# Staging buffer for gated attention outputs of the leading units in the hybrid attention kernel

A Trainium2 kernel in Tile, reviewed for correctness before it was run.

## The reference

~~~python
import jax, jax.numpy as jnp
from jax import lax
import numpy as np
D_MODEL = 1024
BATCH = 1
SEQ = 128
DEPTH = 1
DEC_BATCH = 1
DEC_SEQ = 1024
PAST_LEN = 128
GRID_W = 64
HEAD_DIM = 64
N_HEADS_A = 8
N_KV_A = 2
N_HEADS_B = 8
N_KV_B = 2
WIDTH_A = N_HEADS_A * HEAD_DIM
WIDTH_B = N_HEADS_B * HEAD_DIM
MIX_WIDTH = WIDTH_A + WIDTH_B
KV_W_A = N_KV_A * HEAD_DIM
KV_W_B = N_KV_B * HEAD_DIM
SPLIT_SIZES = (WIDTH_A, KV_W_A, KV_W_A, WIDTH_A, WIDTH_B, KV_W_B, KV_W_B, WIDTH_B)
SPLIT_IDX = tuple(int(v) for v in np.cumsum(SPLIT_SIZES)[:-1])
IN_WIDTH = int(sum(SPLIT_SIZES))
Q_BLOCK = 128
WINDOW = 128
ROPE_THETA = 10000.0
EPS = 1e-6
NEG_INF = -1e30
kernel_name = "hybrid_parallel_gqa_window_diffusion_step"
def rmsnorm(x, gain):
    xf = x.astype(jnp.float32)
    y = xf * lax.rsqrt(jnp.mean(xf * xf, axis=-1, keepdims=True) + EPS)
    return (y * gain.astype(jnp.float32)).astype(x.dtype)
def modulation(cond, w_mod, b_mod):
    m = (jax.nn.silu(cond) @ w_mod + b_mod)[..., None, :]
    shift, scale, gate = jnp.split(m, 3, axis=-1)
    return shift, scale, gate
def axial_rope(n_tokens):
    rows = n_tokens // GRID_W
    row = jnp.repeat(jnp.arange(rows, dtype=jnp.float32), GRID_W)
    col = jnp.tile(jnp.arange(GRID_W, dtype=jnp.float32), rows)
    n_freq = HEAD_DIM // 4
    inv = ROPE_THETA ** (-jnp.arange(n_freq, dtype=jnp.float32) / n_freq)
    ar = row[:, None] * inv[None, :]
    ac = col[:, None] * inv[None, :]
    ang = jnp.concatenate([ar, ar, ac, ac], axis=-1)
    return jnp.cos(ang)[:, None, :], jnp.sin(ang)[:, None, :]
def apply_rope(x, cos, sin):
    xf = x.astype(jnp.float32)
    r1, r2, c1, c2 = jnp.split(xf, 4, axis=-1)
    rot = jnp.concatenate([-r2, r1, -c2, c1], axis=-1)
    return (xf * cos + rot * sin).astype(x.dtype)
def project(h, w_in, qn_a, kn_a, qn_b, kn_b):
    b, t, _ = h.shape
    p = h @ w_in
    q_a, k_a, v_a, g_a, q_b, k_b, v_b, g_b = jnp.split(p, SPLIT_IDX, axis=-1)
    q_a = rmsnorm(q_a.reshape(b, t, N_HEADS_A, HEAD_DIM), qn_a)
    k_a = rmsnorm(k_a.reshape(b, t, N_KV_A, HEAD_DIM), kn_a)
    v_a = v_a.reshape(b, t, N_KV_A, HEAD_DIM)
    q_b = rmsnorm(q_b.reshape(b, t, N_HEADS_B, HEAD_DIM), qn_b)
    k_b = rmsnorm(k_b.reshape(b, t, N_KV_B, HEAD_DIM), kn_b)
    v_b = v_b.reshape(b, t, N_KV_B, HEAD_DIM)
    return q_a, k_a, v_a, g_a, q_b, k_b, v_b, g_b
def sink_column(sink, kv, shape_prefix):
    s = sink.astype(jnp.float32).reshape(kv, -1)[:, :, None, None]
    return jnp.broadcast_to(s, shape_prefix + (1,))
def gqa_dense(q, k, v, sink=None):
    b, t, h, d = q.shape
    kv = k.shape[2]
    qg = q.reshape(b, t, kv, h // kv, d)
    s = jnp.einsum('btkgd,bskd->bkgts', qg, k).astype(jnp.float32) * (d ** -0.5)
    if sink is not None:
        s = jnp.concatenate([sink_column(sink, kv, s.shape[:-1]), s], axis=-1)
        p = jax.nn.softmax(s, axis=-1)[..., 1:]
    else:
        p = jax.nn.softmax(s, axis=-1)
    o = jnp.einsum('bkgts,bskd->btkgd', p.astype(v.dtype), v)
    return o.reshape(b, t, h * d)
def global_attn_latent(q, k_lat, v_lat, k_ctx, v_ctx):
    b, n, h, d = q.shape
    kv = k_lat.shape[2]
    g = h // kv
    k_all = jnp.concatenate([k_ctx, k_lat], axis=1)
    v_all = jnp.concatenate([v_ctx, v_lat], axis=1)
    nb = n // Q_BLOCK
    qb = q.reshape(b, nb, Q_BLOCK, kv, g, d).transpose(1, 0, 2, 3, 4, 5)
    def one_block(qblk):
        s = jnp.einsum('bqkgd,bskd->bkgqs', qblk, k_all).astype(jnp.float32) * (d ** -0.5)
        p = jax.nn.softmax(s, axis=-1).astype(v_all.dtype)
        return jnp.einsum('bkgqs,bskd->bqkgd', p, v_all)
    o = lax.map(one_block, qb)
    return o.transpose(1, 0, 2, 3, 4, 5).reshape(b, n, h * d)
def window_attn_latent(q, k_lat, v_lat, k_ctx, v_ctx, sink):
    b, n, h, d = q.shape
    kv = k_lat.shape[2]
    g = h // kv
    nb = n // Q_BLOCK
    pad = ((0, 0), (Q_BLOCK, Q_BLOCK), (0, 0), (0, 0))
    kp = jnp.pad(k_lat, pad).reshape(b, nb + 2, Q_BLOCK, kv, d)
    vp = jnp.pad(v_lat, pad).reshape(b, nb + 2, Q_BLOCK, kv, d)
    kband = jnp.concatenate([kp[:, :-2], kp[:, 1:-1], kp[:, 2:]], axis=2)
    vband = jnp.concatenate([vp[:, :-2], vp[:, 1:-1], vp[:, 2:]], axis=2)
    qb = q.reshape(b, nb, Q_BLOCK, kv, g, d)
    scale = d ** -0.5
    s_band = jnp.einsum('bnqkgd,bnskd->bnkgqs', qb, kband).astype(jnp.float32) * scale
    qpos = jnp.arange(Q_BLOCK)[:, None]
    kpos = jnp.arange(3 * Q_BLOCK)[None, :] - Q_BLOCK
    rel = kpos - qpos
    abs_j = (jnp.arange(nb) * Q_BLOCK)[:, None, None] + kpos[None]
    valid = (jnp.abs(rel)[None] <= WINDOW) & (abs_j >= 0) & (abs_j < n)
    s_band = jnp.where(valid[None, :, None, None], s_band, NEG_INF)
    s_ctx = jnp.einsum('bnqkgd,bskd->bnkgqs', qb, k_ctx).astype(jnp.float32) * scale
    n_ctx = k_ctx.shape[1]
    s = jnp.concatenate([sink_column(sink, kv, s_ctx.shape[:-1]), s_ctx, s_band], axis=-1)
    p = jax.nn.softmax(s, axis=-1).astype(v_lat.dtype)
    p_ctx = p[..., 1:1 + n_ctx]
    p_band = p[..., 1 + n_ctx:]
    o = (jnp.einsum('bnkgqs,bskd->bnqkgd', p_ctx, v_ctx)
         + jnp.einsum('bnkgqs,bnskd->bnqkgd', p_band, vband))
    return o.reshape(b, n, h * d)
def merge_out(o_a, g_a, o_b, g_b, w_out):
    return jnp.concatenate([o_a * jax.nn.silu(g_a), o_b * jax.nn.silu(g_b)], axis=-1) @ w_out
def setup_inputs(seed: int = 0) -> dict:
    key = jax.random.key(seed)
    ks = jax.random.split(key, 20)
    f32 = jnp.float32
    nrm = lambda k, shape, s: jax.random.normal(k, shape, f32) * s
    return {
        "x_prompt": nrm(ks[0], (BATCH, SEQ, D_MODEL), 1.0),
        "x_sample": nrm(ks[1], (DEC_BATCH, DEC_SEQ, D_MODEL), 1.0),
        "cache_k_a": nrm(ks[2], (DEC_BATCH, DEPTH, PAST_LEN, N_KV_A, HEAD_DIM), 1.0),
        "cache_v_a": nrm(ks[3], (DEC_BATCH, DEPTH, PAST_LEN, N_KV_A, HEAD_DIM), 1.0),
        "cache_k_b": nrm(ks[4], (DEC_BATCH, DEPTH, PAST_LEN, N_KV_B, HEAD_DIM), 1.0),
        "cache_v_b": nrm(ks[5], (DEC_BATCH, DEPTH, PAST_LEN, N_KV_B, HEAD_DIM), 1.0),
        "c": nrm(ks[6], (DEC_BATCH, D_MODEL), 1.0),
        "c_ctx": nrm(ks[7], (D_MODEL,), 1.0),
        "w_mod": nrm(ks[8], (DEPTH, D_MODEL, 3 * D_MODEL), 0.02),
        "b_mod": nrm(ks[9], (DEPTH, 3 * D_MODEL), 0.02),
        "norm_gain": 1.0 + nrm(ks[10], (DEPTH, D_MODEL), 0.02),
        "w_in": nrm(ks[11], (DEPTH, D_MODEL, IN_WIDTH), D_MODEL ** -0.5),
        "qn_a": 1.0 + nrm(ks[12], (DEPTH, HEAD_DIM), 0.02),
        "kn_a": 1.0 + nrm(ks[13], (DEPTH, HEAD_DIM), 0.02),
        "qn_b": 1.0 + nrm(ks[14], (DEPTH, HEAD_DIM), 0.02),
        "kn_b": 1.0 + nrm(ks[15], (DEPTH, HEAD_DIM), 0.02),
        "sink_b": nrm(ks[16], (DEPTH, N_HEADS_B), 0.5),
        "w_out": nrm(ks[17], (DEPTH, MIX_WIDTH, D_MODEL), MIX_WIDTH ** -0.5),
    }
def reference(x_prompt, x_sample, cache_k_a, cache_v_a, cache_k_b, cache_v_b, c, c_ctx,
              w_mod, b_mod, norm_gain, w_in, qn_a, kn_a, qn_b, kn_b, sink_b, w_out):
    n_lat = x_sample.shape[1]
    cos, sin = axial_rope(n_lat)
    xp = x_prompt
    xs = x_sample
    new_k_a, new_v_a, new_k_b, new_v_b = [], [], [], []
    for l in range(DEPTH):
        shift, scale, gate = modulation(c_ctx, w_mod[l], b_mod[l])
        h = rmsnorm(xp, norm_gain[l]) * (1.0 + scale) + shift
        q_a, k_a, v_a, g_a, q_b, k_b, v_b, g_b = project(h, w_in[l], qn_a[l], kn_a[l], qn_b[l], kn_b[l])
        o_a = gqa_dense(q_a, k_a, v_a)
        o_b = gqa_dense(q_b, k_b, v_b, sink_b[l])
        xp = xp + gate * merge_out(o_a, g_a, o_b, g_b, w_out[l])
        new_k_a.append(k_a)
        new_v_a.append(v_a)
        new_k_b.append(k_b)
        new_v_b.append(v_b)
        shift, scale, gate = modulation(c, w_mod[l], b_mod[l])
        h = rmsnorm(xs, norm_gain[l]) * (1.0 + scale) + shift
        q_a, k_a, v_a, g_a, q_b, k_b, v_b, g_b = project(h, w_in[l], qn_a[l], kn_a[l], qn_b[l], kn_b[l])
        q_a = apply_rope(q_a, cos, sin)
        k_a = apply_rope(k_a, cos, sin)
        q_b = apply_rope(q_b, cos, sin)
        k_b = apply_rope(k_b, cos, sin)
        o_a = global_attn_latent(q_a, k_a, v_a, cache_k_a[:, l], cache_v_a[:, l])
        o_b = window_attn_latent(q_b, k_b, v_b, cache_k_b[:, l], cache_v_b[:, l], sink_b[l])
        xs = xs + gate * merge_out(o_a, g_a, o_b, g_b, w_out[l])
    nk_a = jnp.stack(new_k_a, axis=1)
    nv_a = jnp.stack(new_v_a, axis=1)
    nk_b = jnp.stack(new_k_b, axis=1)
    nv_b = jnp.stack(new_v_b, axis=1)
    return (xp, xs, nk_a, nv_a, nk_b, nv_b)
_drawn_inputs = setup_inputs
def setup_inputs(seed=0):
    import zlib
    import numpy as np
    out = dict(_drawn_inputs(seed))
    spreads = {}
    factors = {'cache_k_a': 8.0,
     'cache_v_a': 8.0,
     'cache_k_b': 7.668,
     'cache_v_b': 6.31,
     'norm_gain': 3.059,
     'qn_a': 8.0,
     'kn_a': 2.791,
     'qn_b': 8.0,
     'kn_b': 3.039,
     'sink_b': 8.0}
    for name, (base, spread) in spreads.items():
        noise = np.random.default_rng([zlib.crc32(name.encode()), seed]).standard_normal(out[name].shape)
        drawn = base * np.exp(spread * noise) if base else spread * noise
        out[name] = __import__('jax').numpy.asarray(drawn.astype(out[name].dtype))
    for name, factor in factors.items():
        out[name] = (out[name] * factor).astype(out[name].dtype)
    return out
~~~

## The kernel before

This version deadlocked:

~~~text
DeadlockException: Deadlock detected!
  line 1236, in kernel: with _tile.TileContext(nc) as tc:
~~~

Parts that the change does not touch are left out, as marked.

~~~python
from contextlib import ExitStack
import numpy as np
import concourse.bass as bass
import concourse.tile as tile
from concourse import mybir
from concourse._compat import with_exitstack
F32 = mybir.dt.float32
F32R = mybir.dt.float32r
BF16 = mybir.dt.bfloat16
AF = mybir.ActivationFunctionType
ALU = mybir.AluOpType
AX = mybir.AxisListType
PSUM = bass.MemoryType.PSUM
DRAM = bass.MemoryType.DRAM
P = 128
D = 1024
KT = D // P
HD = 64
NT = 9
TOK = NT * P
NL = 8
GRID_W = 64
THETA = 10000.0
EPS = 1e-6
NEG = -1e30
CQ = {0: 0, 1: 1280}
CG = {0: 768, 1: 2048}
CKV = {0: 512, 1: 1792}
WRAW = 3
KS = (0, 1, 4, 5, 2, 3, 6, 7)
PL_DVE = (4,)
LAG = 3
LEAD = 4
LEADERS = 4
LIGHT = 4.2
PRE = 6
GAP = 5
NAT_AT = (0, 1, 2, 3)
MX_AT = (-4, -3, -2, -2, -1, 4, 5, 5, 7, 7, 8, 8)
MX_LEADER = (0, 0, 1, 1, 2, 2, 3, 3, 4, 4, 5, 5)
MX_END = 10
LEADER_END = 6
SPLIT_LAG = 2
WO_STEPS = ((0, 4, 4), (1, 5, 5), (2, 6), (3, 7), (4, 8, 6), (5, 9), (6, 11))
WO_MID = ((7, 4, 10), (8, 5), (9, 6), (10, 8))
WO_LAST = ((12, 10, 11), (13, 11, 14), (11, 19, 15), (14, 20), (15, 24))
TURN = 2
PUT_LOW = 2
QUERY_AT = (0, 2, 3, 6)
PAD = 2
SECOND_FROM = 5
WARM = (8, 4)
LOADLEAD = 5
OUTRATE = 2.5
PADRATE = 3
POOL_LO = ("gb",)
NOG = 5
PES = 3
GATE_LATE = 2
END_AT = (1, 4, 6, 9)
PROMPT_END = (2, 4, 5, 7)
QTS = 5
PROMPT_LEAD = 4
EX_AT = (2, 2, 5)
EX_TAIL = (1, 1, 3)
ROWS_AT = (1, 1, 4, 6)
ROWS_TAIL = (1, 1, 3, 4)
OUTTAIL = 4.0
KV_ORDER = [0] + list(range(1, NT))
GATE_AT = (3, 7)
QUERY_LAST = (0, 1, 2, 4)
CACHE_AT = 8
VC_AT = 6
ONES_AT = 14
KEY_AT = (1, 3, 4)
KEY_TURN = 3
KEYS = 3
AHEAD = 3
THIRDS = [(0, 512), (512, 768), (768, TOK)]
GROUP = (1, 2, 4)
def place(t):
    return (t - 1) % NT
def in_order(tc, engines=None):
    last = {}
    for ins in tc.nc.cur_bb.bb.instructions:
# ... lines 86 to 88 left out
        if e in last:
            tc.add_manual_dep(ins, last[e].name,
# ... lines 91 to 94 left out
def hybrid_step(ctx, tc, x_prompt, x_sample, cache_k_a, cache_v_a, cache_k_b, cache_v_b,
# ... lines 96 to 102 left out
    dram = ctx.enter_context(tc.tile_pool(name="dram", bufs=1, space=DRAM))
    q_dram = [[dram.tile([P, 1024], F32, name=f"qd{t}_{m}") for m in range(2)] for t in range(NT)]
    g_dram = dram.tile([16 * HD, TOK], F32, name="gd")
    gate_row = dram.tile([2, D], F32, name="gate_row")
    r_dram = [dram.tile([4, P], F32, name=f"rd{i}") for i in range(2 * NL)]
    klb_dram = dram.tile([P, 2, 12, P], F32, name="klbd")
    vb_dram = dram.tile([P, 20, 2, HD], F32, name="vbd")
    of_dram = {(t, g): dram.tile([P, 2, P], F32, name=f"ofd{t}_{g}") for t in range(1, NT) for g in range(2)}
# ... lines 111 to 118 left out
    ps = ctx.enter_context(tc.tile_pool(name="ps", bufs=1, space=PSUM))
    BANKS = {"A": 2, "B": 2, "C": 2, "D": 1, "E": 1}
    turn = {"mm": 0, "tr": 0}
    mm_tags = ["BAAB"]
    def bank(tag, name):
        return ps.tile([P, 512], F32, tag=tag, name=name, bufs=BANKS[tag])
# ... lines 125 to 130 left out
    cst = ctx.enter_context(tc.tile_pool(name="cst", bufs=1))
    ident_r = cst.tile([P, P], F32R, name="ident_r")
    few = ctx.enter_context(tc.tile_pool(name="few", bufs=1, side="right"))
    sink = few.tile([P, 8], F32, name="sink")
    nsink = few.tile([P, 8], F32, name="nsink")
    mhalf = few.tile([P, 8], F32, name="mhalf")
    nc.vector.memset(mhalf, -0.5)
    m_nat = [few.tile([P, 4], F32R, name=f"m_nat{i}") for i in range(2)]
    diag = few.tile([4, 4], F32, name="diag")
    few.tile([P, 8], F32, name="pad0")
    def rsqrt_mean(pool, ss, n, width, name):
        ms = pool.tile([P, width], F32, tag="ms", name=f"ms_{name}")
        nc.vector.tensor_scalar(ms, ss, 1.0 / n, EPS, op0=ALU.mult, op1=ALU.add)
        r = pool.tile([P, width], F32, tag="rs", name=f"rs_{name}")
# ... lines 145 to 147 left out
    hp = ctx.enter_context(tc.tile_pool(name="hT", bufs=1))
    h_tile = {}
    for i, (a, b) in enumerate(THIRDS):
        for lo in range(2):
            for c in range(0, KT, GROUP[i]):
                h_tile[lo, i, c] = hp.tile([P, GROUP[i], b - a], F32R, tag=f"h{lo}{i}{c}", name=f"h{lo}_{i}_{c}")
# ... lines 154 to 160 left out
    sm = p1.enter_context(tc.tile_pool(name="sm", bufs=1))
    gain4 = sm.tile([P, 4, HD], F32, name="gain4")
    gsw4 = sm.tile([P, 4, HD], F32, name="gsw4")
    a_mod = sm.tile([P, KT, 2], F32, name="a_mod")
    b_col = sm.tile([P, KT, 2], F32, name="b_col")
    silc = sm.tile([P, 16], F32, name="silc")
    sm.tile([P, 16], F32, name="pad1")
    wrp = p1.enter_context(tc.tile_pool(name="wr", bufs=WRAW))
    wp = p1.enter_context(tc.tile_pool(name="w", bufs=8))
    ax = p1.enter_context(tc.tile_pool(name="ax", bufs=1))
    class Weights:
# ... lines 172 to 174 left out
        def load(self):
# ... lines 176 to 179 left out
            raw = pool.tile([P, 512], F32, tag="raw", name=f"raw{self.tag}_{k}", bufs=bufs)
# ... lines 181 to 188 left out
        def split(self, eng=None):
            k = len(self.hi)
            h = wp.tile([P, 512], F32R, tag="whi", name=f"whi{self.tag}_{k}")
            l = wp.tile([P, 512], F32R, tag="wlo", name=f"wlo{self.tag}_{k}")
# ... lines 193 to 198 left out
    W_QA = Weights([(CQ[0], 512)], "qa")
    W_QB = Weights([(CQ[1], 512)], "qb")
    W_GA = Weights([(CG[0], 512)], "ga")
    W_KV = Weights([(CKV[0], 256), (CKV[1], 256)], "kv")
    W_GB = Weights([(CG[1], 512)], "gb")
# ... lines 204 to 253 left out
    FIRST = [1, 2, 3, 4, 5, 6]
    with tc.tile_pool(name="st", bufs=2, side="right") as st:
        ident = st.tile([P, P], F32, name="ident", bufs=1)
        nc.sync.dma_start(ident, k_ident)
        nc.vector.tensor_copy(ident_r, ident)
        ident_b = st.tile([P, P], BF16, name="ident_b", bufs=1)
        nc.vector.tensor_copy(ident_b, ident)
        nc.gpsimd.tensor_copy(diag, ident[0:4, 0:4])
        colt = st.tile([P, 48], F32, name="colt", bufs=1)
        nc.sync.dma_start(colt, cols)
        st.tile([P, 16], F32, name="pad3", bufs=1)
        wm = []
        def load_wm(j):
            w = st.tile([P, KT, 2, P], F32, tag="wm", name=f"wm{j}", bufs=3)
# ... lines 268 to 271 left out
        bsc1 = st.tile([P, 8], F32, name="bsc1", bufs=1)
        st.tile([P, 24], F32, name="pad4", bufs=1)
        nc.vector.tensor_scalar(bsc1, colt[:, 32:40], 1.0, None, op0=ALU.add)
        sil2 = silc.rearrange("p (c k) -> p k c", c=2)
        sil32 = st.tile([P, KT, 32], F32, name="sil32", bufs=1)
# ... lines 277 to 279 left out
        def modulate_rows(j):
# ... lines 281 to 285 left out
            mrows[j] = st.tile([P, 256], F32, tag="mrows", name=f"mrows{j}")
            (nc.scalar.copy if j > 1 else nc.vector.tensor_copy)(mrows[j], pm[:, 0:256])
        def modulate(j):
# ... lines 289 to 292 left out
            m4 = st.tile([P, 2, 2], F32, tag="m4", name=f"m4_{j}")
# ... lines 294 to 299 left out
        xT = st.tile([P, KT, TOK], F32, name="xT", bufs=1)
        def load_x(t):
            xn[t] = st.tile([P, D], F32, tag="xn", name=f"xn{t}", bufs=4)
            nc.sync.dma_start(xn[t], x_tile[t])
        def squares(t):
            sq = st.tile([P, D], BF16, tag="sq", name=f"sq{t}", bufs=1)
            ss = st.tile([P, 1], F32, tag="ss", name=f"ss{t}")
            nc.scalar.activation(sq, xn[t], AF.Square, accum_out=ss)
            ms = st.tile([P, 1], F32, tag="ms", name=f"msx{t}")
            nc.gpsimd.tensor_scalar(ms, ss, 1.0 / D, EPS, op0=ALU.mult, op1=ALU.add)
            rx[t] = st.tile([P, 1], F32, tag="rs", name=f"rsx{t}", bufs=4)
# ... lines 311 to 324 left out
        def modulated(j, t0, n, cond):
# ... lines 326 to 329 left out
            hf = st.tile([P, 512], F32, tag="hf", name=f"hf{j}_{t0}", bufs=3)
# ... lines 331 to 382 left out
        sg_tile.append(lambda n: st.tile([P, 512], F32, tag="sg", name=n))
        rest = {3: 7, 4: 8, 5: 0}
        for j in range(1, KT + 2):
# ... lines 386 to 439 left out
            if KT - 2 <= j < KT:
                raw = st.tile([P, KT, 2, P], F32, tag="wm", name=f"raw_qa{j}", bufs=3).rearrange(
# ... lines 442 to 466 left out
    def rope_products(pool, qn, nh, tab_c, tab_s, t, name, bufs=2):
        cb = tab_c[:, t - 1, :].unsqueeze(1).to_broadcast([P, nh, HD])
        ra = pool.tile([P, nh, HD], F32, tag="ra", name=f"ra_{name}", bufs=bufs)
        nc.vector.tensor_tensor(ra, qn, cb, op=ALU.mult)
        rb = pool.tile([P, nh, HD], F32, tag="rb", name=f"rb_{name}", bufs=bufs)
# ... lines 472 to 478 left out
    def rope_tables(pool, which, wait):
        out = []
        for n, src, g in (("tcos", k_cos, gain4), ("tsin", k_sin, gsw4)):
            tab = pool.tile([P, NL, HD], F32, name=f"{n}{which}", bufs=1)
# ... lines 483 to 487 left out
    with tc.tile_pool(name="qt", bufs=2, side="right") as qt:
        for w in (W_QB, W_KV):
            w.pools = [(qt, KT)] * KT
        sil32 = qt.tile([P, KT, 32], F32, name="sil32g", bufs=1)
# ... lines 492 to 505 left out
        def load_wg(i):
            n, b = divmod(i, 2)
            wg.append(qt.tile([P, 4, 512], F32, tag="wg", name=f"wg{i}"))
            nc.sync.dma_start(wg[i], w_mod_g[512 * b : 512 * b + 512, 512 * n : 512 * n + 512].rearrange(
                "(k p) n -> p k n", p=P))
        def query(pq, m, t, tabs, n=1):
# ... lines 512 to 514 left out
            def squares():
                sq = qt.tile([P, 8, HD], F32, tag="sq", name=f"sq{nm}")
                nc.scalar.activation(sq, pqv, AF.Square)
                ss = qt.tile([P, 8], F32, tag="ss", name=f"ss{nm}")
                nc.vector.tensor_reduce(ss, sq, axis=AX.X, op=ALU.add)
                v["r"] = rsqrt_mean(qt, ss, HD, 8, nm)
            def scale():
                qn = qt.tile([P, 8, HD], F32, tag="qn", name=f"qn{nm}")
# ... lines 523 to 526 left out
            def rotated():
                qf = qt.tile([P, 4, 2, HD], F32, tag="qf", name=f"qf{nm}", bufs=3)
# ... lines 529 to 537 left out
            def turned():
# ... lines 539 to 542 left out
                qo = [qt.tile([P, 512], F32R, tag=f"qo{i}", name=f"qo{i}{nm}") for i in range(2)]
# ... lines 544 to 556 left out
        for m in range(2):
            w, nxt = ((W_QA, W_QB), (W_QB, W_KV))[m]
            ts = list(range(1, NT)) + [0]
            for t in ts:
# ... lines 561 to 563 left out
                if (m, t) in ((0, ts[-2]), (1, ts[GATE_AT[0]])):
# ... lines 565 to 567 left out
                    if n == 0:
                        bgt = qt.tile([34, 512], F32, name="bg", bufs=1)
# ... lines 570 to 578 left out
        vc = wrp.tile([P, 512], F32, tag="raw", name="vc")[:, 0:256].rearrange("p (m g d) -> p m g d", m=2, g=2)
# ... lines 580 to 589 left out
    kv = ctx.enter_context(tc.tile_pool(name="kv", bufs=1, side="right"))
    kha = kv.tile([P, 2, 9, P], F32R, name="kha")
    kla = kv.tile([68, 2, 9, P], F32R, name="kla")
    khb = kv.tile([P, 2, 12, P], F32R, name="khb")
    khp = kv.tile([P, 4, P], F32R, name="khp")
    klp = kv.tile([P, 4, P], F32R, name="klp")
    v_hi = kv.tile([P, 20, 2, HD], F32R, name="v_hi")
    v_lo = kv.tile([P, 20, HD], F32R, name="v_lo")
    POS = [0, 2, 3, 5, 6, 8, 9, 11]
# ... lines 599 to 604 left out
    with tc.tile_pool(name="kt", bufs=2) as kt:
        W_GB.pools[WRAW : WRAW + 2] = [(kt, 2)] * 2
        sg_tile.append(lambda n: kt.tile([P, 512], F32, tag="kh", name=n, bufs=KEYS))
# ... lines 608 to 615 left out
        for n, src in (("kcos", k_cos), ("ksin", k_sin)):
            tabs.append(kt.tile([P, NL, HD], F32, name=n, bufs=1))
# ... lines 618 to 620 left out
        def put_keys(k2, blk, idx, nm, n):
            def turned():
# ... lines 623 to 630 left out
                else:
                    nc.scalar.copy(kha[:, :, blk, :], p4[:, 0:2])
                    low = [(kla[0:64, :, blk, :], p4[0:64, 0:2], kha[0:64, :, blk, :])]
                    lb = kt.tile([P, 2, P], F32R, tag="lb", name=f"lb{nm}")
# ... lines 635 to 650 left out
        def high_values(src, j):
            vb = kt.tile([P, 2, 2, HD], F32R, tag="vb", name=f"vb{j}")
# ... lines 653 to 655 left out
        def key(pk, t, idx):
# ... lines 657 to 659 left out
            def squares():
                sq = kt.tile([P, 2, 2, HD], F32, tag="sq", name=f"sq{nm}", bufs=1)
                nc.scalar.activation(sq, pkv[:, :, 0], AF.Square)
                ss = kt.tile([P, 4], F32, tag="ss", name=f"ss{nm}")
# ... lines 664 to 666 left out
                if t == 0:
                    vn = kt.tile([P, 4, HD], F32, name="vn", bufs=1).rearrange("p (m g) d -> p m g d", m=2)
# ... lines 669 to 671 left out
            def scale():
                kn = kt.tile([P, 4, HD], F32, tag="kn", name=f"kn{nm}", bufs=1)
# ... lines 674 to 681 left out
            def final():
                k2 = kt.tile([P, 4, 2, HD], F32, tag="kh", name=f"k2{nm}", bufs=KEYS)
# ... lines 684 to 696 left out
        def cached():
            k2 = kt.tile([P, 4, 2, HD], F32, tag="kh", name="k2c", bufs=KEYS)
# ... lines 699 to 714 left out
        later(1, lambda: sg_tile.append(lambda n: wrp.tile([P, 512], F32, tag="raw", name=n)))
        mm_tags[0] = "BC"
        qs = ctx.enter_context(tc.tile_pool(name="qs", bufs=2, side="right"))
        qp = ctx.enter_context(tc.tile_pool(name="qp", bufs=2, side="right"))
        order = [(t, 0, g) for t in range(1, NT) for g in range(2)]
        units = order[:LEADERS]
        for u, (t, m, g) in enumerate(order):
            if LEADERS + u < len(order):
                units.append(order[LEADERS + u])
            units.append((t, 1, g))
        units += [(0, m, g) for g in range(2) for m in range(2)]
        NU = len(units)
        TAIL = max(i for i, u in enumerate(units) if u[1] == 0 and u[0]) + 2
# ... lines 728 to 730 left out
        def u_load(i):
# ... lines 732 to 734 left out
            qt_ = pool.tile([P, 512], F32R, tag="qt", name=f"qt{i}", bufs=bufs)
            nc.sync.dma_start(qt_.bitcast(F32), q_dram[t][m][:, 512 * g : 512 * g + 512])
            qtile[i] = qt_
        def max_items(i):
# ... lines 739 to 741 left out
            def item(h, b):
                if i not in mxtile:
                    mxtile[i] = qs.tile([P, 4, 3], F32, tag="mx", name=f"mx{i}", bufs=3)
# ... lines 745 to 755 left out
            def finish():
                qb_ = qp.tile([68, 512], F32R, tag="qb", name=f"qb{i}", bufs=2)
# ... lines 758 to 760 left out
                if t > 0:
                    m4 = qs.tile([P, 4], F32, tag="m4", name=f"m4{i}", bufs=3)
# ... lines 763 to 790 left out
    w3 = ctx.enter_context(tc.tile_pool(name="w3", bufs=4, side="right"))
    w2 = ctx.enter_context(tc.tile_pool(name="w2", bufs=2, side="right"))
# ... lines 793 to 813 left out
    def late_gates(pg, ch, ts):
        n = ts.stop - ts.start
        sg = wrp.tile([P, 512], F32, tag="raw", name=f"sg1_{ch}_{ts.start}")[:, 0:n]
# ... lines 817 to 828 left out
    def weight_items(i):
# ... lines 830 to 833 left out
        def small(name):
            return qs.tile([P, 4], F32, tag=name, name=f"{name}{i}")
        def first(n):
            if t:
                penat[i] = late_pools["qp2"].tile([P, 4, 512], F32, tag="pen", name=f"pen{i}")[:, :, 0:n]
            else:
                penat[i] = w3.tile([P, 512], F32, tag="pe", name=f"pen{i}", bufs=PES).rearrange(
# ... lines 841 to 848 left out
            n = P * (p1_ - p0)
            if h == 0:
                first(n)
            lhs = qtile[i][:, P * h : P * h + P]
            s = bank("A", f"sn{i}_{h}")[:, 0:n]
            nc.tensor.matmul(s, lhs, khb[:, g, p0:p1_, :], start=True, stop=False)
            nc.tensor.matmul(s, lhs, late_pools["klb"][:, g, p0:p1_, :], start=False, stop=True)
            m0 = P if t == 1 else 0
            nc.vector.tensor_tensor_reduce(s, s, mask[:, m0 : m0 + n], -1.0, nsink[:, 4 * g + h : 4 * g + h + 1],
                                           op0=ALU.add, op1=ALU.min, accum_out=v["nm"][:, h : h + 1])
            later(1, lambda: exp(h, s, -1.0))
        def prompt():
            first(P)
            s = bank("A", f"sn{i}")
            for h in range(4):
                hs = slice(P * h, P * h + P)
                nc.tensor.matmul(s[:, hs], qtile[i][:, hs], khp[:, 2 + g, :], start=True, stop=False)
                nc.tensor.matmul(s[:, hs], qtile[i][:, hs], klp[:, 2 + g, :], start=False, stop=True)
            mx = small("mx4")
            nc.vector.tensor_reduce(mx, s.rearrange("p (h n) -> p h n", h=4), axis=AX.X, op=ALU.max)
            nc.vector.scalar_tensor_tensor(v["nm"], mx, -1.0, nsink[:, 4 * g : 4 * g + 4], op0=ALU.mult, op1=ALU.min)
            for h in range(4):
                exp(h, s[:, P * h : P * h + P], 1.0)
        def finish():
            nc.gpsimd.tensor_tensor(v["ex"], v["nm"], sink[:, 4 * g : 4 * g + 4], op=ALU.add)
            if t:
                later(ex_at[0], sinks)
                later(ex_at[1], total)
                later(ex_at[2], divide)
            else:
                sinks()
                later(1, total)
                later(1, divide)
        def sinks():
            nc.scalar.activation(v["ex"], v["ex"], AF.Exp)
        def total():
            nc.gpsimd.tensor_tensor(v["sum"], v["sum"], v["ex"], op=ALU.add)
        def divide():
            nc.vector.reciprocal(v["inv"], v["sum"])
            if t == 0:
                for h in range(4):
                    nc.vector.tensor_scalar(penat[i][:, h], penat[i][:, h], v["inv"][:, h : h + 1], None, op0=ALU.mult)
                return
            later(rows_at[0], turned)
            later(rows_at[1], put)
            later(rows_at[2], rows)
            later(rows_at[3], lambda: nc.gpsimd.tensor_tensor(sgl[i], sgl[i], v["rows"], op=ALU.mult))
        def turned():
            v["pt"] = bank("A", f"pti{i}")[0:4, 0:P]
            nc.tensor.transpose(v["pt"], v["inv"], ident_r.bitcast(F32))
        def put():
            iv = areas["spare"][0:4, 512 : 512 + P]
            nc.scalar.copy(iv, v["pt"])
            nc.sync.dma_start(rd, iv)
        def rows():
            v["rows"] = areas["spare"][:, 512:768].rearrange("p (c n) -> p c n", c=2)
            for s in range(2):
                nc.sync.dma_start(v["rows"][HD * s : HD * s + HD],
                                  rd.rearrange("(c s) n -> s c n", s=2)[s : s + 1].to_broadcast([HD, 2, P]))
        return ([lambda h=h: item(h) for h in range(4)] if t else [prompt]), finish
    wo_raw, wo_parts, wo_big = {}, {}, {}
    STAGE = {0: (1, 0, 7), 1: (0, 0, 7), 2: (1, 0, 6), 3: (0, 0, 6), 4: (1, 0, 7), 5: (0, 0, 7), 6: (1, 0, 7),
             7: (0, 1, 6), 8: (1, 1, 6), 9: (1, 1, 4), 10: (0, 1, 6)}
    def h_slot(lo, i, c, name):
        t = hp.tile([P, GROUP[i], THIRDS[i][1] - THIRDS[i][0]], F32R, tag=f"h{lo}{i}{c}", name=name)
        return t.rearrange("p k n -> p (k n)")
    def load_wo(i, pool=None):
        n, k = divmod(i, KT)
        if i in STAGE:
            wo_raw[i] = h_slot(*STAGE[i], f"wraw{i}").bitcast(F32)
        else:
            wo_raw[i] = pool.tile([P, 512], F32, tag="yt", name=f"wraw{i}")
        nc.sync.dma_start(wo_raw[i], w_out[P * k : P * k + P, 512 * n : 512 * n + 512])
    def wo_place(lo, i):
        if i < 8:
            return h_slot(lo, 0, i, f"wo{lo}_{i}")
        if i < 12:
            return h_slot(lo, 1, 2 * (i - 8), f"wo{lo}_{i}")
        a, o = divmod(4 * lo + i - 12, 3)
        if a not in wo_big:
            wo_big[a] = h_slot(a // 2, 2, 4 * (a % 2), f"wo_big{a}")
        return wo_big[a][:, 512 * o : 512 * o + 512]
    def split_wo(i, *then):
        raw = wo_raw.pop(i)
        hi, lo = (wo_place(j, i) for j in range(2))
        wo_parts[i] = hi, lo
        nc.vector.tensor_copy(hi, raw)
        (nc.gpsimd if i % 2 else nc.vector).tensor_tensor(lo, raw, hi, op=ALU.subtract)
        for j in then:
            load_wo(j, late_pools.get("b2"))
    def wo_steps(steps):
        for i, at, *then in steps:
            later(at, lambda i=i, then=then: split_wo(i, *then))
    mask = qp.tile([P, 512], BF16, name="mask", bufs=1)
    mask32 = wrp.tile([P, 512], F32, tag="raw", name="mask32")
    nc.sync.dma_start(mask32, k_mask)
    later(2, lambda: nc.vector.tensor_copy(mask, mask32))
    u_load(2)
    for i in range(4):
        load_wo(i)
    wo_steps(WO_STEPS)
    def third_1():
        for i in (7, 8, 9):
            load_wo(i)
        wo_steps(WO_MID)
    areas = {}
    def third_2():
        spare = areas["spare"] = h_slot(1, 2, 4, "spare").bitcast(F32)
        wo_big[2] = h_slot(1, 2, 0, "wo_big2")
        gate = areas["gate"] = spare[:, 0:512], wo_big[2].bitcast(F32)[:, 1024:1536]
        later(3, lambda: finished(gate))
    def finished(gate):
        p1.close()
        late_pools["qp2"] = ctx.enter_context(tc.tile_pool(name="qp2", bufs=1, side="right"))
        kvb = ctx.enter_context(tc.tile_pool(name="kvb", bufs=1, side="right"))
        klb = late_pools["klb"] = kvb.tile([P, 2, 12, P], F32R, name="klb")
        vb = late_pools["v_b"] = kvb.tile([P, 20, 2, HD], F32R, name="v_b")
        nc.sync.dma_start(klb.bitcast(F32), klb_dram)
        nc.sync.dma_start(vb.bitcast(F32), vb_dram)
        late_pools["ogp"] = ctx.enter_context(tc.tile_pool(name="ogp", bufs=NOG, side="right"))
        late_pools["b2"] = ctx.enter_context(tc.tile_pool(name="b2", bufs=2, side="right"))
        for i in (12, 13):
            load_wo(i, late_pools["b2"])
        wo_steps(WO_LAST)
        for n in range(2):
            nc.sync.dma_start(gate[n], gate_row[0:1, 512 * n : 512 * n + 512].to_broadcast([P, 512]))
    marks.update({512: third_1, 768: third_2})
    early_of = ax.tile([P, 512], F32, name="early_of")
    def blocks(t, m, g):
        if t == 0:
            return [((khp[:, g, :], klp[0:68, g, :]) if m == 0 else 0, 18 + g)]
        if m == 0:
            return [((kha[:, g, b, :], kla[:, g, b, :]), 2 * b + g) for b in range(9)]
        p0, p1_ = window(t)
        at = {p: b + 1 for b, p in enumerate(POS)}
        return [(p - p0, 2 * at.get(p, 0) + g) for p in range(p0, p1_)]
    pvb, og = {}, {}
    nsl = [0]
    outq, held = [], [0]
    def load_gate(i):
        if i < NU:
            t, m, g = units[i]
            sgl[i] = w2.tile([P, 2, P], F32, tag="sgl", name=f"sgl{i}")
            h0 = HD * (8 * m + 4 * g)
            nc.sync.dma_start(
                sgl[i], g_dram[h0 : h0 + 4 * HD, P * place(t) : P * place(t) + P].rearrange("(c p) n -> p c n", p=P))
    def parts_tiles(i, b):
        return [w3.tile([P, 512], F32R, tag=n, name=f"{n}{i}_{b}") for n in ("ph", "pl")]
    def scores(i, b, blk):
        t, m, g = units[i]
        s = bank("B", f"st{i}_{b}")
        ph, pl = parts_tiles(i, b)
        if m == 1:
            o = P * blk[0]
            for h in range(4):
                nc.tensor.transpose(s[:, P * h : P * h + P], penat[i][:, h, o : o + P], ident_r.bitcast(F32))
            nc.scalar.copy(ph, s)
            later(1, lambda: nc.vector.tensor_tensor(pl, s, ph, op=ALU.subtract))
            return ph, pl
        kh, kl = blk[0]
        nc.tensor.matmul(s, kh, qtile[i], start=True, stop=False)
        nc.tensor.matmul(s, kl, qbtile[i], start=False, stop=True)
        pe = w3.tile([P, 512], F32, tag="pe", name=f"pe{i}_{b}", bufs=PES)
        nc.scalar.activation(pe, s, AF.Exp)
        nc.scalar.copy(ph, pe)
        if b in PL_DVE:
            later(1, lambda: nc.vector.tensor_tensor(pl, pe, ph, op=ALU.subtract))
        else:
            nc.gpsimd.tensor_tensor(pl, pe, ph, op=ALU.subtract)
        return ph, pl
    def values(i, b, last, blk, ph, pl):
        t, m, g = units[i]
        j = blk[1]
        if b == 0:
            pvb[i] = bank("C", f"pv{i}")
        pv = pvb[i]
        two = (late_pools["v_b"] if m else v_hi)[:, j].rearrange("p s d -> p (s d)")
        nc.tensor.matmul(pv, two, ph, start=(b == 0), stop=False)
        if m == 0:
            nc.tensor.matmul(pv[0:64, :], v_lo[:, j, :], ph, start=False, stop=False)
        nc.tensor.matmul(pv, two, pl, start=False, stop=last)
        if not last:
            return
        v = {}
        def inverse():
            v["rs"] = w2.tile([64, 512], F32, tag="rs", name=f"rs{i}", bufs=1)
            if m == 1:
                nc.scalar.copy(v["rs"], pv[64:128, :])
                return
            nc.scalar.activation(v["rs"], pv[64:128, :], AF.Ln)
            nc.scalar.activation(v["rs"], v["rs"], AF.Exp, scale=-1.0)
        def gated():
            rs = v["rs"]
            if i < LEADERS:
                of = early_of[:, 256 * (i % 2) : 256 * (i % 2) + 256]
            else:
                o = 768 + 256 * (i % 2)
                of = areas["spare"][:, o : o + 256]
            of = of.rearrange("p (c n) -> p c n", c=2)
            pvv = pv[0:64, :].rearrange("p (c s n) -> p c s n", s=2, n=P)
            srv = rs.rearrange("p (c s n) -> p c s n", s=2, n=P)
            for s in range(2):
                nc.vector.tensor_tensor(of[64 * s : 64 * s + 64], pvv[:, :, s, :], srv[:, :, s, :],
                                        op=ALU.add if m else ALU.mult)
            nc.gpsimd.tensor_tensor(of, of, sgl.pop(i), op=ALU.mult)
            later(GATE_LATE, lambda: load_gate(i + 2))
            v["of"] = of
        def parts():
            if m == 0 and t:
                nc.sync.dma_start(of_dram[t, g], v["of"])
            else:
                split_out(t, 2 * m + g, v["of"])
        ends = END_AT if t else PROMPT_END
        for n, f in zip(ends, (inverse, gated, parts)):
            later(n, f)
        if m == 1:
            later(ends[3], lambda: outq.extend(out_items(t, g)))
    def split_out(t, a, of):
        while held[0] == NOG:
            outq.pop(0)()
        held[0] += 1
        oh, ol = (late_pools["ogp"].tile([P, 2, P], F32R, tag=n, name=f"{n}{t}_{a}") for n in ("ogh", "ogl"))
        nc.scalar.copy(oh, of)
        og[t, a] = oh, ol
        later(1, lambda: nc.gpsimd.tensor_tensor(ol, of, oh, op=ALU.subtract))
    def fetch(t, g):
        ofl = areas["spare"][:, 1280:1536].rearrange("p (c n) -> p c n", c=2)
        nc.sync.dma_start(ofl, of_dram[t, g])
        later(3, lambda: split_out(t, g, ofl))
    po, yt, gt = {}, {}, {}
    def load_sum(t, n):
        hs = slice(512 * n, 512 * n + 512)
        yt[n] = late_pools["b2"].tile([P, 512], F32, tag="yt", name=f"yt{t}_{n}")
        nc.sync.dma_start(yt[n], x_tile[t][:, hs])
        gt[n] = areas["gate"][n]
        if t == 0:
            gt[n] = w3.tile([P, 512], F32, tag="pe", name=f"gt{n}", bufs=PES)
            nc.sync.dma_start(gt[n], gate_row[1:2, hs].to_broadcast([P, 512]))
    def out_items(t, g):
        last = t == units[-1][0]
        def mm(n, k, p):
            if k == KS[0] and p == 0:
                po[n] = bank("DE"[n], f"po{t}_{n}")
            if n == 0 and k == KS[4] and p == 0:
                for j in range(2):
                    load_sum(t, j)
            oh, ol = (a[:, k % 2, :] for a in og[t, k // 2])
            a, lo = ((oh, 0), (oh, 1), (ol, 0))[p]
            nc.tensor.matmul(po[n], a, wo_parts[KT * n + k][lo], start=(k == KS[0] and p == 0),
                             stop=(k == KS[-1] and p == 2))
            if n == 1 and k % 2 == 1 and p == 2:
                held[0] -= 1
            if k == KS[-1] and p == 2:
                for q in (slice(0, 256), slice(256, 512)) if last and n else (slice(0, 512),):
                    nc.vector.tensor_tensor(po[n][:, q], po[n][:, q], gt[n][:, q], op=ALU.mult)
                    nc.vector.tensor_tensor(yt[n][:, q], po[n][:, q], yt[n][:, q], op=ALU.add)
                    nc.sync.dma_start(y_tile[t][:, 512 * n + q.start : 512 * n + q.stop], yt[n][:, q])
        ks = KS[4 * g : 4 * g + 4]
        return [lambda n=n, k=k, p=p: mm(n, k, p)
                for kk in ((ks[:2], ks[2:]) if last else (ks,)) for n in range(2) for k in kk for p in range(3)]
    slots, start, last_use = [], [], []
    for i in range(NU):
        if i >= TAIL and units[i][0]:
            slots += [None] * GAP
        start.append(len(slots))
        bl = blocks(*units[i])
        slots += [(i, b, b == len(bl) - 1, blk) for b, blk in enumerate(bl)]
        slots += [None] * (PAD - len(bl))
    due = {}
    def put(s, f):
        due.setdefault(s, []).append(f)
    before = None
    for i, (t, m, g) in enumerate(units):
        if m == 0:
            items, done = max_items(i)
            if t == 0:
                end = start[i] - LEAD
                at = [end - 1]
            elif i <= LEADERS:
                at, end = [start[i] - 9 + a for a in MX_LEADER], start[i] - 9 + LEADER_END
            else:
                at, end = [start[before] + a for a in MX_AT], start[before] + MX_END
            before = i
            last_use.append(start[i] + len(blocks(t, m, g)) - 1)
        else:
            items, done = weight_items(i)
            if t == 0:
                at = [start[i] - PROMPT_LEAD]
            else:
                at = [(start[i] - GAP if i >= TAIL else start[i - 1]) + j for j in NAT_AT]
            end = at[-1] + 1
            last_use.append(at[-1])
            if t:
                put(start[i], lambda t=t, g=g: fetch(t, g))
        if i > 2:
            held_by = max([j for j in range(i) if (j > 4 and j % QTS == 0) == (i > 4 and i % QTS == 0)][-1 if i > 4 and i % QTS == 0 else -4:][:1] or [-1])
            first = max(at[0] - LOADLEAD, last_use[held_by] + 1 if held_by >= 0 else 0, 0)
            assert first <= at[0] or first == 0, (i, first, at)
            put(first, lambda i=i: u_load(i))
        if i == 0:
            continue
        for s, f in zip(at, items):
            put(s, f)
        put(end, done)
    credit, live = 0.0, []
    rate = [0.0]
    def fill(n):
        rate[0] = min(rate[0] + n, 8.0)
        while light and rate[0] >= light[0][0]:
            n, f = light.pop(0)
            rate[0] -= n
            f()
    for _ in range(2):
        fill(PRE)
        tick()
    load_gate(0)
    load_gate(1)
    for s in range(len(slots) + LAG + PROMPT_END[3]):
        tick()
        if s < len(slots):
            live.append((slots[s], slots[s] and scores(slots[s][0], slots[s][1], slots[s][3])))
        for f in due.get(s, ())[:1]:
            f()
        fill(LIGHT / 2)
        for f in due.get(s, ())[1:]:
            f()
        fill(LIGHT / 2)
        rate_ = OUTTAIL if s >= start[TAIL] - GAP else OUTRATE if s < len(slots) and slots[s] else PADRATE
        credit = min(credit + rate_, 6.0) if outq else 0.0
        while outq and credit >= 1.0:
            outq.pop(0)()
            credit -= 1.0
        if s >= LAG and live:
            slot, parts = live.pop(0)
            if slot:
                values(*slot, *parts)
    assert not light
    for f in outq:
        f()
    in_order(tc)
def _consts():
    f = np.float32
    inv = (f(THETA) ** (-np.arange(16, dtype=f) / f(16))).astype(f)
    tok = np.arange(NL * P)
    row = (tok // GRID_W).astype(f)
    col = (tok % GRID_W).astype(f)
    ar, ac = row[:, None] * inv[None, :], col[:, None] * inv[None, :]
    ang = np.concatenate([ar, ar, ac, ac], axis=-1).astype(np.float64)
    sign = np.concatenate([-np.ones(16), np.ones(16)] * 2)
    lay = lambda a: np.ascontiguousarray(a.astype(f).reshape(NL, P, HD).transpose(1, 0, 2))
    i = np.arange(P)
    q, k = i[:, None], i[None, :]
    prev = np.where(k >= q, 0.0, NEG).astype(f)
    nxt = np.where(k <= q, 0.0, NEG).astype(f)
    z = np.zeros((P, 2 * P), f)
    return {
        "k_ident": np.eye(P, dtype=f),
        "k_cos": lay(np.cos(ang)),
        "k_sin": lay(np.sin(ang) * sign),
        "k_mask": np.concatenate([prev, z, nxt], axis=1),
    }
def _layout(c, c_ctx, norm_gain, b_mod, w_mod):
    cols = np.concatenate([a.reshape(-1, P) for a in (c, c_ctx, norm_gain, b_mod)]).T
    w = w_mod[0].reshape(KT, P, 3, KT, P)
    ss = np.stack([w[:, :, 1], w[:, :, 0]], axis=2).transpose(3, 1, 0, 2, 4)
    return {"cols": cols, "w_mod_ss": ss, "w_mod_g": w_mod[0][:, 2 * D :]}
_INS = ["x_prompt", "x_sample", "cache_k_a", "cache_v_a", "cache_k_b", "cache_v_b", "cols", "w_mod_ss", "w_mod_g",
        "b_mod", "w_in", "qn_a", "kn_a", "qn_b", "kn_b", "sink_b", "w_out"]
_OUTS = [((1, 128, 1024), "float32"), ((1, 1024, 1024), "float32")] + [((1, 1, 128, 2, 64), "float32")] * 4
def kernel(**inputs):
    import numpy as _np
    import concourse.bacc as _bacc
    import concourse.tile as _tile
    from concourse import mybir as _mybir
    from concourse.bass_utils import run_bass_kernel_spmd as _run
    nc = _bacc.Bacc("TRN2", target_bir_lowering=False, num_devices=1)
    arrays, args = {}, []
    inputs.update(_layout(**{name: _np.asarray(inputs[name]) for name in ("c", "c_ctx", "norm_gain", "b_mod", "w_mod")}))
    given = {name: inputs[name] for name in _INS}
    given.update(_consts())
    for name, a in given.items():
        a = _np.ascontiguousarray(a)
        arrays[f"in_{name}_dram"] = a
        args.append(nc.dram_tensor(f"in_{name}_dram", a.shape, _mybir.dt.from_np(a.dtype), kind="ExternalInput").ap())
    for i, (shape, dtype) in enumerate(_OUTS):
        dt = _mybir.dt.from_np(_np.dtype(dtype))
        args.append(nc.dram_tensor(f"out_{i}_dram", shape, dt, kind="ExternalOutput").ap())
# ... lines 1236 to 1240 left out
~~~

## The change

The kernel runs five global-attention units ahead of the first windowed unit, so that the remaining gate projections can hide among them. Each unit's normalised and gated output is staged in SBUF. The change keeps only the first two units in the small `early_of` tile of the phase-one pools. From the third unit on, the output is staged in the `spare` area carved from the consumed activation tiles, so the phase-one pools can be closed and their memory reused.

~~~diff
--- before.py
+++ after.py
@@ -1038,9 +1038,9 @@
             nc.scalar.activation(v["rs"], pv[64:128, :], AF.Ln)
             nc.scalar.activation(v["rs"], v["rs"], AF.Exp, scale=-1.0)
         def gated():
             rs = v["rs"]
-            if i < LEADERS:
+            if i < 2:
                 of = early_of[:, 256 * (i % 2) : 256 * (i % 2) + 256]
             else:
                 o = 768 + 256 * (i % 2)
                 of = areas["spare"][:, o : o + 256]
~~~

## The check

The check is the build for the chip, then a run in the instruction-level simulator with its race detector on. The run must end, and the outputs must be finite and agree with the reference within bounds. The ways it can end:

A. it passes
B. a data race: two accesses to the same memory (SBUF, PSUM or DRAM) that nothing orders, a PSUM bank conflict among them
C. a semaphore race: a wait that different increments can meet, or an increment or clear that is not ordered with a wait and can change what the wait sees
D. deadlock or hang: instructions wait on each other for ever, whether the build finds the cycle, the simulator stops, or the run times out
E. NaN or inf turns up in an output or on the way
F. wrong values: finite, but they differ from the reference by more than the check allows
G. a read of memory that was never written or still holds another tile's data, or an access out of bounds
H. the build refuses the kernel: no space, an operand or instruction that the hardware rules do not allow, or a check of the builder such as low-precision accumulation
I. the chip stops the program with an error

## The review, before the run

**The old cycle.** `early_of` comes from `ax`, which `p1.close()` in `finished` frees. The pools opened next (`qp2`, `kvb`, `ogp`, `b2`) take over that memory, and the sync queue then issues `nc.sync.dma_start(klb.bitcast(F32), klb_dram)`. `in_order(tc)` appears to pin each engine to code order. A store from `early_of` that comes after a sync load into a pool over `ax` therefore waits for that load, while the load waits for `early_of` to be released.

**Slot arithmetic.** Units 0 to 3 have nine blocks each, so their last slots are 8, 17, 26 and 35. `values` runs `LAG` = 3 slots later, and `END_AT` puts `gated` at +4 and `parts` at +6.
- Unit 0: gated 15, stored 17.
- Unit 1: gated 24, stored 26.
- Unit 2: gated 33, stored 35.
- Unit 3: gated 42, stored 44.

Unit 5 is (1,1,0), and its first weight item is due at slot 36. That item reads `late_pools["qp2"]` and `late_pools["klb"]`. The earlier version traced to the end, so `finished` ran by slot 36, and unit 3 used `early_of` after the close. That explains the deadlock, and the change removes it.

**When `third_2` and `finished` run.** Two conditions remain. `finished` must come after slot 26, or unit 1 may repeat the cycle. `third_2` must be traced before slot 33, or `areas["spare"]` is a missing key.

The light queue is partly hidden. A natural count is 4 channel chunks times 24 matmuls, at 256/512 and 384/512 of a unit each, or 48 + 72 = 120. `PRE` supplies 12 and each slot supplies 4.2, so 108 / 4.2 = 25.7. That places `third_2` in slot 25 and `finished` at the tick of slot 28, so both conditions hold. One cost unit per matmul would total 192 and reach `third_2` near slot 42, which the earlier trace excludes. `u_load(5)` falls due at slot 31. If its hidden pool is `qp2`, as `QTS` suggests, `finished` is bounded by 31.

**`spare` under the new users.** Units 2 and 3 write columns 768:1024 and 1024:1280. The gate row is at 0:512, the inverse rows at 512:768 and the fetched output at 1280:1536, so nothing overlaps. Unit 4 reuses 768:1024 at slot 51, after unit 2's store at 35. Tile orders that write after the store's read. If `gated` became the first write to `spare`, it would wait only for the light matmuls, which are earlier on PE.

**Other reuse checked.**
- `sgl` has two slots. `load_gate(5)` is traced at slot 44, its multiply by `rows` at 51, and unit 5's `gated` at 54.
- `qb` has two slots. Unit 2's is written at slot 15, after unit 0's last read at 8. Unit 6's is written at 46, after unit 3's last read at 35.
- `qt`: unit 4 replaces unit 0 and unit 6 replaces unit 1, both after the last use.
- `of_dram` is a tracked DRAM tile. `fetch(1,0)` at slot 45 follows the store at 17, and `fetch(2,g)` comes much later.
- The wo staging slots in thirds 0 and 1 are split before reuse. `wo_big[0..2]` and `spare` occupy the four third-2 slots without overlap.
- `b2` holds wo 12 and 13, then 11, 14 and 15. The last split is 24 ticks after `finished`, near slot 52, before the first `load_sum`.

**Shapes and numerics.** Both branches give a [128, 256] fp32 view that is rearranged the same way, and the arithmetic is unchanged. `spare` is an F32R tile bitcast to F32, as units 4 onward already use it. All of `of` is written, in two 64-partition halves, before it is read. PSUM use is untouched.

**Least trusted place.** The position of `finished` relative to unit 1's store at slot 26 deserves the least trust. It depends on light costs that are not shown, and the margin is about two slots.

Chances: A 74%, B 3%, C 1%, D 12%, E 1%, F 4%, G 2%, H 3%, I 0%.

Forecast: A

## The result

The version gave wrong values.

~~~text
output 0 (1, 128, 1024): relative error 3.772e-06 (under 2e-2 is asked for); farthest at (0, 42, 383): 0.30594074726104736 for 0.3061026930809021
output 1 (1, 1024, 1024): relative error 1.673e-01 (under 2e-2 is asked for); farthest at (0, 1014, 148): -3.3015904426574707 for -27.992225646972656
output 2 (1, 1, 128, 2, 64): relative error 5.121e-07 (under 2e-2 is asked for); farthest at (0, 0, 99, 1, 1): -4.903204441070557 for -4.903197288513184
output 3 (1, 1, 128, 2, 64): relative error 5.361e-07 (under 2e-2 is asked for); farthest at (0, 0, 36, 1, 20): -8.382220268249512 for -8.382230758666992
output 4 (1, 1, 128, 2, 64): relative error 5.006e-07 (under 2e-2 is asked for); farthest at (0, 0, 102, 1, 36): -2.6656084060668945 for -2.665599822998047
output 5 (1, 1, 128, 2, 64): relative error 5.473e-07 (under 2e-2 is asked for); farthest at (0, 0, 88, 0, 1): 6.177326679229736 for 6.177336692810059
~~~

## The repair

A later version passed the same check. Against the failing version:

~~~diff
--- before.py
+++ after.py
@@ -1036,19 +1036,19 @@
                 nc.scalar.copy(v["rs"], pv[64:128, :])
                 return
             nc.scalar.activation(v["rs"], pv[64:128, :], AF.Ln)
             nc.scalar.activation(v["rs"], v["rs"], AF.Exp, scale=-1.0)
         def gated():
             rs = v["rs"]
             if i < 2:
                 of = early_of[:, 256 * (i % 2) : 256 * (i % 2) + 256]
             else:
-                o = 768 + 256 * (i % 2)
+                o = 768 + 256 * (i % 2 if t else i % 3)
                 of = areas["spare"][:, o : o + 256]
             of = of.rearrange("p (c n) -> p c n", c=2)
             pvv = pv[0:64, :].rearrange("p (c s n) -> p c s n", s=2, n=P)
             srv = rs.rearrange("p (c s n) -> p c s n", s=2, n=P)
             for s in range(2):
                 nc.vector.tensor_tensor(of[64 * s : 64 * s + 64], pvv[:, :, s, :], srv[:, :, s, :],
                                         op=ALU.add if m else ALU.mult)
             nc.gpsimd.tensor_tensor(of, of, sgl.pop(i), op=ALU.mult)
             later(GATE_LATE, lambda: load_gate(i + 2))
~~~

## Why

**The fault.** Two lines do not fit together at the end of the unit list. `gated` picks its staging columns with `o = 768 + 256 * (i % 2)`. `split_out` reads that staging twice: at once with `nc.scalar.copy(oh, of)`, and one tick later with `later(1, lambda: nc.gpsimd.tensor_tensor(ol, of, oh, op=ALU.subtract))`. Two columns sets suffice only if unit i+2's `gated` is traced after unit i's delayed subtract.

**Which units meet.** `order` has 16 entries, so the sample units are 0 to 31 and the prompt units are 32 to 35. Unit 31 is (8,1,1) and unit 33 is (0,1,0). Both are odd, so both get columns 1024:1280.

**The count.** Let e be unit 31's last slot. `values` runs `LAG` = 3 slots after its slot.

- Unit 31: `values` at e+3. With `END_AT = (1, 4, 6, 9)`, `gated` is at e+7 and `parts` at e+9, where `oh` is copied. The subtract falls due at e+10.
- Unit 32 starts at e+1. It has one block padded to `PAD = 2` slots, so unit 33 starts at e+3.
- Unit 33: `values` at e+6. With `PROMPT_END = (2, 4, 5, 7)`, `gated` is at e+10.

Both fall in the same tick, whatever the length of unit 31's window. Unit 33's `gated` was queued at e+6, unit 31's subtract only at e+9. If `tick` serves equal times in queueing order, `gated` is traced first. Its body is not shown.

**The result.** Then `oh` holds unit 31's rounded output, and `ol` holds unit 33's output minus `oh`. The output matmuls add `oh` and `ol`, so their sum is about unit 33's output: the prompt's heads stand in for block 8's second window group.

By this count the overwrite reaches `og[8, 3]` alone. The farthest element of output 1 is token 1014, which lies in block 8 (tokens 896 to 1023). Output 0 is right at 3.772e-06, because no prompt unit is overwritten early. Unit 32's subtract is at e+10 and unit 34's `gated` at e+12. Unit 33's subtract is at e+12 and unit 35's `gated` at e+14.

The race detector has no ground for complaint. Dependencies follow the traced order, so the overwrite and the subtract are properly ordered, only in the wrong order.

**The repair.** `i % 2 if t else i % 3` moves the prompt units:

- Unit 32 takes 1280:1536, which `fetch(8, 1)` filled at unit 31's start and which was read out by four slots later.
- Unit 33 takes 768:1024, last used by unit 30, whose subtract is long past.
- Unit 34 takes 1024:1280 at e+12, after unit 31's subtract at e+10.
- Unit 35 takes 1280:1536 at e+14, after unit 32's subtract at e+10.

No two live stagings overlap any more, so this cures the fault rather than hiding it. Sample units keep `i % 2` and are unaffected.

**What is not to blame.** `if i < 2:` stays in the passing version. The faulty line was already there as an untouched line; the earlier version deadlocked in the build, so it never gave values. The evidence does not settle how the 1.673e-01 is composed, nor whether any other block carried an error.

## On a chip

It would do harm on a chip as well: the overwrite is traced before the subtract and all waits follow that order, so block 8 would come out wrong on every run, with no error raised. This rests on the code and the simulator's values; no chip run is shown.

## The review in hindsight

The review missed it in the section on `spare`: "Unit 4 reuses 768:1024 at slot 51, after unit 2's store at 35." That is true, but it checked one reuse at the start and let it stand for every reuse of the parity scheme. The `else` branch also serves units 5 to 35. Spacing is smallest at the end, where prompt units take two slots each and switch from `END_AT` to `PROMPT_END`.

It also assumed the read of `of` ends with the store. For units 0 to 3 it does, since `parts` sends them to `of_dram`. For windowed and prompt units `parts` calls `split_out`, whose subtract is queued with `later(1, ...)`. "All of `of` is written, in two 64-partition halves, before it is read" is true but covers half of the question; the other half is whether it survives until its last read.

The same slot arithmetic, carried to units 31 and 33, gives e+10 for both the subtract and the overwrite. That tie is visible without `tick`, and was worth naming as the least trusted place.

The review's conclusion that the change removes the deadlock was borne out: the run ended. It did look at untouched lines, but the slots it worked out end at 54, well before the prompt units. The former version deadlocked in the build, so it gave no evidence about its tail.

## What to carry to other kernels

When a change clears a build failure, the version before it gave no values at all, so untouched lines may carry faults of their own; review them too. For a hand-carved staging area picked by a modulus, count the last read of one use, deferred reads included, against the first write of the next, at the place where units are shortest and where two timing tables meet. A race detector is no help here: an overwrite traced before a late read is ordered and simply gives wrong values.
